# Two modulated layers: gated feed-forward, recurrent-pool mixing and gMLP mixing

A Trainium2 kernel in raw Bass, and a series of changes to it. Each change is traced through the code, then its result is given.

The sync engine streams weight tiles into four `w_raw` slots; the scalar engine copies each into `w_hi`, the vector engine puts the remainder into `w_lo`, and the tensor engine sums three products of high and low parts in PSUM. Norms pass through `tbuf` unit by unit: the vector engine scales, the scalar engine writes `xn_hi`, and the vector engine writes the remainder `xn_lo`. Beside this, Pool loads modulation weights into `m_raw`, scales them by `silu_c` and adds them into two `m_acc` slots, which the tensor engine reduces in `take_jobs`. The steps in `STEPS` are feed-forward, recurrent-pool and gMLP blocks, and buffers of successive parts share SBUF bytes. Explicit semaphores order everything between the engines.

## The inputs

The reference program's inputs, by name, type and shape:

~~~text
x: float32 [1, 256, 1024]
c: float32 [1, 1024]
ctx: float32 [1, 256, 1024]
c_ctx: float32 [1024]
mod_w: float32 [2, 1024, 9216]
mod_b: float32 [2, 9216]
norm_g: float32 [2, 3, 1024]
ffn_w1: float32 [2, 2, 1024, 2816]
ffn_w3: float32 [2, 2, 1024, 2816]
ffn_w2: float32 [2, 2, 2816, 1024]
ab_w_in: float32 [1, 1024, 4096]
pool_w: float32 [1, 4, 64, 64]
pool_scale: float32 [1, 256]
hgrn_lb: float32 [2, 2, 768]
hgrn_norm_g: float32 [1, 768]
ab_w_out: float32 [1, 1024, 1024]
gmlp_w_in: float32 [1, 1024, 2048]
gmlp_ln_g: float32 [1, 1024]
gmlp_ln_b: float32 [1, 1024]
gmlp_w_s: float32 [1, 8, 128, 128]
gmlp_b_s: float32 [1, 8, 128]
gmlp_w_out: float32 [1, 1024, 1024]
final_g: float32 [1024]
~~~

## The kernel

This version passes the check below. Parts that the changes do not touch are left out, as marked.

~~~python
from contextlib import ExitStack
from types import SimpleNamespace
import numpy as np
import concourse.bass as bass
from concourse import mybir
F32 = mybir.dt.float32
F32R = mybir.dt.float32r
U8 = mybir.dt.uint8
ALU = mybir.AluOpType
ACT = mybir.ActivationFunctionType
AX = mybir.AxisListType
P = 128
D = 1024
KC = D // P
LAT = 256
CTX = 256
BOTH = LAT + CTX
FF = 2816
NF = FF // P
NF_FIRST = 12
POOL_TILES = 2
HEADS = 6
DH = 128
D_HGRN = HEADS * DH
GRID_W = 64
PAD = 8
ROWS = LAT // GRID_W
RW = GRID_W + 2 * PAD
N_MOD = 9
GROUPS = 8
EPS = 1e-6
LEVELS = 8
SLOTS = 4
C_NORM, C_FINAL, C_LB, C_HG, C_PS, C_C, C_CC, N_PAR = 0, 48, 56, 80, 86, 88, 96, 104
def plan():
    steps, p, q, ev, nrm, unit = [], 0, 0, 0, 0, 0
    def ffn(layer, j, T, f0, nf, last):
        nonlocal p, q
        s = SimpleNamespace(kind="ffn", layer=layer, j=j, T=T, f0=f0, nf=nf, pA=p, pB=p + nf, q0=q, last=last)
        p += nf + nf // 2
        q += nf
        s.pEnd = p
        steps.append(s)
    def mix(kind, layer, n_in, n_out):
        nonlocal p
        steps.append(SimpleNamespace(kind=kind, layer=layer, pA=p, pB=p + n_in, pEnd=p + n_in + n_out))
        p += n_in + n_out
# ... lines 48 to 55 left out
STEPS, N_PAIRS = plan()
N_TILES = 2 * N_PAIRS
JOBS = [(0, v, m) for m in (2, 3, 4) for v in (0, 1)] + [(0, 0, m) for m in range(5, 9)] \
    + [(1, 0, m) for m in range(9)]
JOBS_AT = {"F0B": (0, 1), "F1A": (2, 3), "F1B": (4, 5), "AB": (6, 7), "ABout": (8, 9), "F3B": (10, 11),
           "F4B": (12, 13), "F4end": (14, 15), "Gout": (16, 17), "F6B": (18,)}
def build(nc, t):
    stack = ExitStack()
    with stack:
        _build(nc, t, stack)
def _build(nc, t, stack):
    def sb(name, shape, dt=F32, within=stack):
        return within.enter_context(nc.sbuf_tensor(name, shape, dt))
# ... lines 69 to 83 left out
    ones = sb("ones", [P, P])
    masks = sb("masks", [P, LEVELS, P], U8)
    inv_cnt = sb("inv_cnt", [P, POOL_TILES, GRID_W])
    par_rows = sb("par_rows", [P, P])
    mb_rows = sb("mb_rows", [P, 2, P])
    par = sb("par", [P, N_PAR])
    mod_b = sb("mod_b", [P, 2, N_MOD * KC])
    mods = sb("mods", [P, 3, N_MOD * KC])
    silu_c = sb("silu_c", [P, 2 * KC])
    lb_t = sb("lb_t", [P, 4, 2 * HEADS])
    lb = sb("lb", [P, 2 * HEADS])
    one_lb = sb("one_lb", [P, 2 * HEADS])
    eps = sb("eps", [P, 1])
    stat = sb("stat", [P, 8])
    part = ExitStack()
    xin = sb("xin", [P, 4, D], within=part)
    m_first = sb("m_first", [P, 8, D], within=part)
    part.close()
    part = ExitStack()
    h_hi = sb("h_hi", [P, NF_FIRST * BOTH], F32R, within=part)
    h_lo = sb("h_lo", [P, NF_FIRST * BOTH], F32R, within=part)
    part.close()
    part = ExitStack()
    Fg = sb("Fg", [P, 2, BOTH], within=part)
    Fb = sb("Fb", [P, 2 * BOTH], within=part)
    Kd = sb("Kd", [P, 2, 2, BOTH], within=part)
    Qd = sb("Qd", [P, 2, 2, LAT], within=part)
    Vd = sb("Vd", [P, 2, 4, DH], within=part)
    Am = sb("Am", [P, 2, P], within=part)
    Ax = sb("Ax", [P, 2, P], within=part)
# ... lines 114 to 134 left out
    bs = sb("bs", [P, D], within=part)
    sv = sb("sv", [P, 2, LAT], within=part)
    part.close()
    part = ExitStack()
    yT = sb("yT", [P, KC, LAT], within=part)
    yo = sb("yo", [P, 2, D], within=part)
    part.close()
    ps = stack.enter_context(nc.psum_tensor("ps", [P, 8, 512], F32))
    sem = SimpleNamespace()
    for name in (
        "consts params xin_full m_first_full0 m_first_full1 pool_w gm_in "
        "raw_full0 raw_full1 raw_full2 raw_full3 hi_done lo_done tile_used "
        "m_full0 m_full1 pool_seq acc_done mod_red mod_fin first_red "
        "dve act pe_x x_upd sq_done sq_used rms_done rstd_done t_done xhi_done xn_done "
        "silu_done gated hhi_done hlo_done "
        "ev_act ev_dve sig_done f_done v_done kq0_done gathered kq_upd k_final q_final lvl_done cp_done "
        "kt_done kt_copied s_done s_copied o_done o_copied oss_done orms_done o_scaled py_done pm_done g_sig "
        "u_done vt_done ln_a ln_d ws_t wsT_done sv_done sv_read y_done yt_done yo_done out_done"
    ).split():
        setattr_free(sem, name, stack.enter_context(nc.semaphore(name)))
    raw_full = [sem.raw_full0, sem.raw_full1, sem.raw_full2, sem.raw_full3]
    m_full = [sem.m_full0, sem.m_full1]
    def tok(T):
        return slice(0, T)
    def y_at(T, d):
        if T == BOTH:
            return ps[:, 4 + d if d < 4 else d - 4, :]
        return ps[:, 4 + d // 2, LAT * (d % 2):LAT * (d % 2) + LAT]
    def ssq_bank(T):
        return 4 if T == BOTH else 0
    def mod_cols(layer, ctx, m):
        row = 2 if layer else ctx
        return mods[:, row, m * KC:(m + 1) * KC]
    def h_at(buf, T, f):
        return buf[:, f * T:(f + 1) * T] if isinstance(f, int) else buf[:, bass.ds(f * T, T)]
    def ap3(buf, width, offset, *dims):
        return bass.AP(buf, offset, [[width, P], *[list(d) for d in dims]])
    def picked_k(par_, B, lat_only, ctx_only=False):
        n, off = (LAT if lat_only or ctx_only else BOTH), par_ * 2 * BOTH + (LAT if ctx_only else 0)
        return ap3(Kd, 4 * BOTH, off, (2 * B, n // (2 * B)), (BOTH + B, 2), (1, B))
    def picked_q(par_, B):
        return ap3(Qd, 4 * LAT, par_ * 2 * LAT, (2 * B, LAT // (2 * B)), (LAT + B, 2), (1, B))
    def blocks(B):
        return (Fg, 2 * BOTH, 0) if B == 1 else (Fb, 2 * BOTH, block_at(B))
    def block_at(B):
        at, b = 0, 2
        while b < B:
            at += 2 * BOTH // b
            b *= 2
        return at
    def other_k(B, ctx_only=False):
        buf, width, at = blocks(B)
        n = BOTH // B
        pairs, skip = (CTX // (2 * B), LAT // B) if ctx_only else (n // 2, 0)
        return ap3(buf, width, at + skip + 1, (2, pairs), (n - 1, 2), (0, B))
    def other_q(B):
        buf, width, at = blocks(B)
        n = BOTH // B
        return ap3(buf, width, at + n + 1, (2, LAT // B // 2), (-n - 1, 2), (0, B))
    def as3(ap, B):
        return ap.rearrange("p (n two b) -> p n two b", two=2, b=B)
    def in_pairs(e, p0, n, body):
        done = 0
        if n >= 4:
            with e.Fori(0, n // 2) as i:
                body(i * 2, p0 % 2)
                body(i * 2 + 1, (p0 + 1) % 2)
            done = n // 2 * 2
        for l in range(done, n):
            body(l, (p0 + l) % 2)
    block = stack.enter_context(nc.Block())
    @block.sync
    def _(sp):
        sp.dma_start(ident[:, :], t.ident).then_inc(sem.consts, 16)
        sp.dma_start(masks[:, :, :], t.masks).then_inc(sem.consts, 16)
        sp.dma_start(inv_cnt[:, :, :], t.inv_cnt).then_inc(sem.consts, 16)
        sp.dma_start(par_rows[0:N_PAR, :], t.params).then_inc(sem.params, 16)
        sp.dma_start(mb_rows[0:N_MOD * KC, :, :], t.mod_b.rearrange("l (r c) -> r l c", c=P)).then_inc(sem.params, 16)
        sp.dma_start(xin[:, 0:2, :], t.x.rearrange("(n p) d -> p n d", p=P)).then_inc(sem.xin_full, 16)
        sp.dma_start(xin[:, 2:4, :], t.ctx.rearrange("(n p) d -> p n d", p=P)).then_inc(sem.xin_full, 16)
        first = t.mod_w[0].rearrange("(k p) c -> p k c", p=P)
        for g in range(4):
            half = [sem.m_first_full0, sem.m_first_full1][g % 2]
            if g >= 2:
                sp.wait_ge(sem.first_red, g - 1)
            sp.dma_start(m_first[:, 4 * (g % 2):4 * (g % 2) + 4, :],
                         first[:, 4 * (g % 2):4 * (g % 2) + 4, (g // 2) * D:(g // 2 + 1) * D]).then_inc(half, 16)
        def load(n, slot, src, free=True):
            if free:
                sp.wait_ge(sem.hi_done, n - (SLOTS - 1))
                sp.wait_ge(sem.lo_done, n - (SLOTS - 1))
            dst = w_raw[:, slot, :]
            if len(src.shape) == 3:
                dst = dst.rearrange("p (k c) -> p k c", k=KC)
            sp.dma_start(dst, src).then_inc(raw_full[slot], 16)
        def cols(w, c):
            v = w.rearrange("(k p) c -> p k c", p=P)
            return v[:, :, c * P:(c + 1) * P] if isinstance(c, int) else v[:, :, bass.ds(c * P, P)]
        def rows(w, r):
            return w[r * P:(r + 1) * P, :] if isinstance(r, int) else w[bass.ds(r * P, P), :]
        for s in STEPS:
            if s.kind == "ffn":
                w1, w3, w2 = t.w1[s.layer, s.j], t.w3[s.layer, s.j], t.w2[s.layer, s.j]
                def up(l, parity, skip=0):
                    for j, w in enumerate((w1, w3)):
                        load(2 * (s.pA + skip + l) + j, 2 * parity + j, cols(w, l + (s.f0 + skip)), free=skip or s.pA)
                def down(l, parity):
                    for j in range(2):
                        load(2 * (s.pB + l) + j, 2 * parity + j, rows(w2, l * 2 + (s.f0 + j)))
# ... lines 244 to 250 left out
            elif s.kind == "ab":
# ... lines 252 to 256 left out
                for i, c in enumerate(tiles):
                    load(2 * s.pA + i, (2 * s.pA + i) % SLOTS, cols(t.ab_w_in, c))
                    if i == 1:
                        sp.wait_ge(sem.pool_w, 1)
                        for g in range(4):
                            r = 64 * (g % 2)
                            sp.dma_start(pw[r:r + 64, g // 2, r:r + 64], t.pool_w[g]).then_inc(sem.pool_w, 16)
                for i in range(KC):
                    load(2 * s.pB + i, (2 * s.pB + i) % SLOTS, rows(t.ab_w_out, i))
            else:
                sp.wait_ge(sem.tile_used, 2 * s.pA + SLOTS)
                sp.dma_start(ws[:, :, :], t.gmlp_w_s.rearrange("g p q -> p g q")).then_inc(sem.gm_in, 16)
                for dst, src in ((ln_g, t.gmlp_ln_g), (ln_b, t.gmlp_ln_b), (bs, t.gmlp_b_s)):
                    sp.dma_start(dst[:, :], src[None, :].to_broadcast((P, D))).then_inc(sem.gm_in, 16)
                in_pairs(sp, s.pA, 8, lambda l, parity: [
                    load(2 * (s.pA + l) + j, 2 * parity + j, cols(t.gmlp_w_in, l * 2 + j)) for j in range(2)])
                in_pairs(sp, s.pB, 4, lambda l, parity: [
                    load(2 * (s.pB + l) + j, 2 * parity + j, rows(t.gmlp_w_out, l * 2 + j)) for j in range(2)])
        for n in range(2):
            sp.wait_ge(sem.yo_done, n + 1)
            sp.dma_start(t.out[n * P:(n + 1) * P, :], yo[:, n, :]).then_inc(sem.out_done, 16)
        sp.wait_ge(sem.out_done, 32)
    @block.gpsimd
    def _(pool):
        pool.wait_ge(sem.act, 1)
        def load(w, col, kk, g):
            src = w.rearrange("(k p) c -> p k c", p=P)[:, 2 * kk:2 * kk + 2]
            src = src[:, :, col] if isinstance(col, slice) else src[:, :, bass.ds(col, D)]
            pool.dma_start(m_raw[:, kk % 2, :, :], src).then_inc(m_full[kk % 2], 16)
        def job(w, col, vec, j, slot):
            seq = j * (2 * KC - 2)
            pool.wait_ge(sem.acc_done, j + 1)
            pool.wait_ge(sem.act, 1)
            for kk in range(2):
                load(w, col, kk, 0)
            pool.wait_ge(sem.mod_red, j + 1)
            pool.wait_ge(sem.act, 1)
            n = 0
            for k in range(KC):
                if k % 2 == 0:
                    pool.wait_ge(m_full[(k // 2) % 2], (j * 2 + (k // 4) + 1) * 16)
                    pool.wait_ge(sem.act, 1)
                src = m_raw[:, (k // 2) % 2, k % 2, :]
                dst = m_acc[:, slot, :] if k == 0 else src
                nc.gpsimd.tensor_scalar(dst, src, silu_c[:, vec * KC + k:vec * KC + k + 1], 0.0,
                                        ALU.mult, ALU.add).then_inc(sem.pool_seq, 1)
                n += 1
                if k:
                    pool.wait_ge(sem.pool_seq, seq + n)
                    add = nc.gpsimd.tensor_tensor(m_acc[:, slot, :], m_acc[:, slot, :], src, ALU.add)
                    add.then_inc(sem.pool_seq if k < KC - 1 else sem.acc_done, 1)
                    n += 1
                if k in (1, 3):
                    pool.wait_ge(sem.pool_seq, seq + n)
                    pool.wait_ge(sem.act, 1)
                    load(w, col, k // 2 + 2, 0)
        def modules(layer, vecs, m0, n, j0):
            w = t.mod_w[layer]
            def two(i, j):
                if len(vecs) == 2:
                    for v in vecs:
                        job(w, (i + m0) * D, v, j + v, (j0 + v) % 2)
                else:
                    for r in range(2):
                        job(w, (i * 2 + (m0 + r)) * D, vecs[0], j + r, (j0 + r) % 2)
            rounds = n if len(vecs) == 2 else n // 2
            with pool.Fori(0, rounds) as i:
                two(i, i * 2 + j0)
            if rounds * 2 // len(vecs) < n:
                c = (m0 + n - 1) * D
                job(w, slice(c, c + D), vecs[0], j0 + n - 1, (j0 + n - 1) % 2)
        modules(0, (0, 1), 2, 3, 0)
        modules(0, (0,), 5, 4, 6)
        modules(1, (0,), 0, 9, 10)
    @block.scalar
    def _(act):
        def split(n, slot):
            act.wait_ge(raw_full[slot], raw_count(n, slot))
            act.wait_ge(sem.tile_used, n + 1)
            nc.scalar.activation(w_hi[:, slot, :], w_raw[:, slot, :], ACT.Copy).then_inc(sem.hi_done, 1)
        def split_next(l, p0, parity):
            for j in range(2):
                split((l + (p0 + 1)) * 2 + j, 2 * (1 - parity) + j)
        def publish(u, dst, bias=None):
            act.wait_ge(sem.t_done, u + 1)
            if bias is None:
                nc.scalar.activation(dst, tbuf[:, u % 3, :], ACT.Copy).then_inc(sem.xhi_done, 1)
            else:
                nc.scalar.activation(dst, tbuf[:, u % 3, :], ACT.Identity, bias=bias).then_inc(sem.xhi_done, 1)
        def norm(nrm, ev, T, shifts, u0):
            for d in range(KC):
                act.wait_ge(sem.x_upd, 8 * ev + d + 1)
                i = 8 * nrm + d
                if i >= 2:
                    act.wait_ge(sem.sq_used, i - 1)
                nc.scalar.activation(sq[:, d % 2, tok(T)], xT[:, d, tok(T)], ACT.Square).then_inc(sem.sq_done, 1)
            act.wait_ge(sem.sq_used, 8 * nrm + 8)
            nc.scalar.activation(rms[:, tok(T)], ps[:, ssq_bank(T), tok(T)], ACT.Sqrt, bias=eps[:, 0:1],
                                 scale=1.0 / D).then_inc(sem.rms_done, 1)
            if shifts is None:
                return
            for u, (k, c) in enumerate(norm_units(T)):
                publish(u0 + u, xn_hi[:, k, c * LAT:(c + 1) * LAT], shifts[c][:, k:k + 1])
# ... lines 360 to 365 left out
        for si, s in enumerate(STEPS):
# ... lines 367 to 370 left out
                def up(l, parity):
                    split_next(l, s.pA, parity)
                    act.wait_ge(sem.tile_used, (l + s.pA) * 2 + 1 + SLOTS)
                    act.wait_ge(sem.gated, l + (s.q0 + 1))
                    nc.scalar.activation(act_s[:, qpar(s, parity), tok(s.T)], ps[:, 2 * parity, tok(s.T)],
                                         ACT.Silu).then_inc(sem.silu_done, 1)
                    act.wait_ge(sem.gated, l + (s.q0 + 3))
                    nc.scalar.activation(h_at(h_hi, s.T, l), hm[:, qpar(s, parity), tok(s.T)],
                                         ACT.Copy).then_inc(sem.hhi_done, 1)
# ... lines 380 to 384 left out
            elif s.kind == "ab":
                norm(NRM[si], EV_BEFORE[si], BOTH, shift_of(mod_cols, 0, 3, BOTH), U0[si])
                def gathers(h):
                    for L in range(1, LEVELS + 1):
                        B = 1 << (L - 1)
                        act.wait_ge(sem.kq_upd, 16 * h + 2 * L - 1)
                        if h >= 1 and L == 1:
                            act.wait_ge(sem.lvl_done, 5 * h)
                        nc.scalar.activation(as3(Kc[:, L, :], B), picked_k(h % 2, B, True), ACT.Copy).then_inc(sem.gathered, 1)
                        act.wait_ge(sem.kq_upd, 16 * h + 2 * L)
                        nc.scalar.activation(as3(Qc[:, L, :], B), picked_q(h % 2, B), ACT.Copy).then_inc(sem.gathered, 1)
                def hp1(h):
                    act.wait_ge(sem.kt_done, h + 1)
                    nc.scalar.activation(kT[:, :, :], ps[:, 7, :].rearrange("p (a b) -> p a b", a=4), ACT.Copy).then_inc(sem.kt_copied, 1)
                    act.wait_ge(sem.s_done, h + 1)
                    nc.scalar.activation(Sd[:, :, :], ps[:, 7, 0:2 * DH].rearrange("p (a b) -> p a b", a=2), ACT.Copy).then_inc(sem.s_copied, 1)
                def hp2(h):
                    act.wait_ge(sem.o_done, h + 1)
                    nc.scalar.activation(osq, ps[:, 6, 0:LAT], ACT.Square)
                    nc.scalar.activation(Os[:, h, :], ps[:, 6, 0:LAT], ACT.Copy).then_inc(sem.o_copied, 1)
                    act.wait_ge(sem.oss_done, h + 1)
                    if h >= 1:
                        act.wait_ge(sem.o_scaled, h)
                    nc.scalar.activation(orms, ps[:, 7, 0:LAT], ACT.Sqrt, bias=eps[:, 0:1], scale=1.0 / DH).then_inc(sem.orms_done, 1)
                for p, what, h in AB_PAIRS:
                    par_ = (s.pA + p) % 2
# ... lines 411 to 451 left out
            else:
# ... lines 453 to 471 left out
                for n in range(2):
# ... lines 473 to 475 left out
                    act.wait_ge(sem.ln_a, 2 * n + 1)
                    nc.scalar.activation(stat[:, 3:4], stat[:, 2:3], ACT.Sqrt, bias=eps[:, 0:1], scale=1.0 / D).then_inc(sem.ln_a, 1)
                for g in range(GROUPS):
                    publish(U0[si] + 8 + g, xn_hi[:, g, 0:LAT])
# ... lines 480 to 482 left out
    def _(dve):
        chain = [0]
        def link(ins):
            chain[0] += 1
            ins.then_inc(sem.dve, 1)
            dve.wait_ge(sem.dve, chain[0])
        def split(n, slot):
            dve.wait_ge(sem.hi_done, n + 1)
            nc.vector.tensor_tensor(w_lo[:, slot, :], w_raw[:, slot, :], w_hi[:, slot, :].bitcast(F32),
                                    ALU.subtract).then_inc(sem.lo_done, 1)
        def split_next(l, p0, parity):
            for j in range(2):
                split((l + (p0 + 1)) * 2 + j, 2 * (1 - parity) + j)
        def slot_read(u):
            if u >= 3:
                dve.wait_ge(sem.xn_done, u - 2)
        def publish(u, dst_hi, dst_lo, bias=None):
            dve.wait_ge(sem.xhi_done, u + 1)
            hi = dst_hi.bitcast(F32)
            if bias is None:
                ins = nc.vector.tensor_tensor(dst_lo, tbuf[:, u % 3, :], hi, ALU.subtract)
            else:
                ins = nc.vector.scalar_tensor_tensor(out=dst_lo, in0=tbuf[:, u % 3, :], scalar=bias, in1=hi,
                                                     op0=ALU.add, op1=ALU.subtract)
            ins.then_inc(sem.xn_done, 1)
        def norm(nrm, T, scales, shifts, u0):
            dve.wait_ge(sem.rms_done, nrm + 1)
            nc.vector.reciprocal(rstd[:, tok(T)], rms[:, tok(T)]).then_inc(sem.rstd_done, 1)
            dve.wait_ge(sem.rstd_done, nrm + 1)
            if scales is None:
                for k in range(KC):
                    nc.vector.scalar_tensor_tensor(out=yT[:, k, :], in0=xT[:, k, 0:LAT], scalar=par[:, C_FINAL + k:C_FINAL + k + 1],
                                                   in1=rstd[:, 0:LAT], op0=ALU.mult, op1=ALU.mult).then_inc(sem.y_done, 1)
                return
            units = norm_units(T)
            def scaled(u):
                k, c = units[u]
                slot_read(u0 + u)
                nc.vector.scalar_tensor_tensor(out=tbuf[:, (u0 + u) % 3, :], in0=xT[:, k, c * LAT:(c + 1) * LAT],
                                               scalar=scales[c][:, k:k + 1], in1=rstd[:, c * LAT:(c + 1) * LAT],
                                               op0=ALU.mult, op1=ALU.mult).then_inc(sem.t_done, 1)
            scaled(0)
            for u, (k, c) in enumerate(units):
                if u + 1 < len(units):
                    scaled(u + 1)
                cc = slice(c * LAT, (c + 1) * LAT)
                publish(u0 + u, xn_hi[:, k, cc], xn_lo[:, k, cc], shifts[c][:, k:k + 1])
        def finish_mod(row, m, src, n=KC):
            layer = 1 if row == 2 else 0
            dst = mods[:, row, m * KC:(m + 1) * KC]
            ins = nc.vector.tensor_tensor(dst, src, mod_b[:, layer, m * KC:(m + 1) * KC], ALU.add)
            if m % 3 == 1:
                link(ins)
                g = C_NORM + (layer * 3 + m // 3) * KC
                ins = nc.vector.scalar_tensor_tensor(out=dst, in0=dst, scalar=1.0, in1=par[:, g:g + KC],
                                                     op0=ALU.add, op1=ALU.mult)
            elif m in (2, 8):
# ... lines 540 to 542 left out
        def take_jobs(at):
            for j in JOBS_AT[at]:
                layer, vec, m = JOBS[j]
                dve.wait_ge(sem.mod_red, j + 3)
                link(finish_mod(2 if layer else vec, m, ps[:, 7, 0:KC]))
                nc.vector.tensor_copy(stat[:, 7:8], eps[:, 0:1]).then_inc(sem.mod_fin, 1)
        def evict(ev, T, tiles, gates):
            dve.wait_ge(sem.tile_used, tiles + SLOTS)
            for d in range(KC):
                y = y_at(T, d)
                for c in range(T // LAT):
                    cc = slice(c * LAT, (c + 1) * LAT)
                    ins = nc.vector.scalar_tensor_tensor(out=xT[:, d, cc], in0=y if T == LAT else y[:, cc],
                                                         scalar=gates[c][:, d:d + 1], in1=xT[:, d, cc],
                                                         op0=ALU.mult, op1=ALU.add)
                ins.then_inc(sem.x_upd, 1)
        nc.vector.memset(ones[:, :], 1.0)
        link(nc.vector.memset(eps[:, :], EPS))
        for s_, n_ in ((sem.tile_used, SLOTS), (sem.gated, 2), (sem.mod_red, 2), (sem.acc_done, 1)):
            dve.sem_inc(s_, n_)
        dve.wait_ge(sem.pe_x, 1)
        nc.vector.tensor_copy(par[:, :], ps[:, 0, 0:N_PAR])
        link(nc.vector.tensor_copy(mod_b[:, :, :], ps[:, 0, P:P + 2 * P].rearrange("p (a b) -> p a b", a=2)[:, :, 0:N_MOD * KC]))
        assert chain[0] == DVE_PARAMS
        L0, L1 = par[:, C_LB:C_LB + 12], par[:, C_LB + 12:C_LB + 24]
        link(nc.vector.tensor_tensor(lb_t[:, 2, :], L0, L1, ALU.max))
        nc.vector.tensor_tensor(lb_t[:, 0, :], L0, lb_t[:, 2, :], ALU.subtract)
        link(nc.vector.tensor_tensor(lb_t[:, 1, :], L1, lb_t[:, 2, :], ALU.subtract))
        assert chain[0] == DVE_LB
        for k in range(KC):
            dve.wait_ge(sem.pe_x, 2 + k)
            nc.vector.tensor_copy(xT[:, k, :], ps[:, X_BANKS[k % 4], :]).then_inc(sem.x_upd, 1)
        dve.wait_ge(sem.act, 2)
        link(nc.vector.tensor_tensor(lb_t[:, 2, :], lb_t[:, 0, :], lb_t[:, 1, :], ALU.add))
# ... lines 577 to 580 left out
        split(1, 1)
        dve.wait_ge(sem.first_red, 4)
        sums = ps[:, 5, 0:4 * KC].rearrange("p (c two) -> p two c", two=2)
        for m in range(2):
            for v in range(2):
                link(finish_mod(v, m, sums[:, v, m * KC:(m + 1) * KC]))
        nc.vector.tensor_copy(stat[:, 7:8], eps[:, 0:1]).then_inc(sem.mod_fin, 1)
        for si, s in enumerate(STEPS):
            if s.kind == "ffn":
# ... lines 590 to 592 left out
                def up(l, parity):
# ... lines 594 to 601 left out
                    nc.vector.tensor_tensor(h_at(h_lo, s.T, l), hm[:, qp, tok(s.T)], h_at(h_hi, s.T, l).bitcast(F32),
                                            ALU.subtract).then_inc(sem.hlo_done, 1)
                in_pairs(dve, s.pA, s.nf, up)
                take_jobs(f"F{si}B")
# ... lines 606 to 612 left out
            elif s.kind == "ab":
# ... lines 614 to 617 left out
                def updates(h):
                    hp = h % 2
                    for L in range(1, LEVELS):
                        B = 1 << (L - 1)
# ... lines 622 to 633 left out
                    B = P
# ... lines 635 to 656 left out
                def hp2(h):
                    dve.wait_ge(sem.orms_done, h + 1)
                    link(nc.vector.reciprocal(orstd, orms))
                    dve.wait_ge(sem.o_copied, h + 1)
                    nc.vector.scalar_tensor_tensor(out=Os[:, h, :], in0=Os[:, h, :], scalar=par[:, C_HG + h:C_HG + h + 1],
                                                   in1=orstd, op0=ALU.mult, op1=ALU.mult).then_inc(sem.o_scaled, 1)
                for p, what, h in AB_PAIRS:
# ... lines 664 to 676 left out
                    elif what == "fb":
                        hp = h % 2
                        for j in range(2):
# ... lines 680 to 685 left out
                            ins = nc.vector.tensor_scalar(Kd[:, hp, j, :], Fg[:, j, :], -1.0, 1.0, ALU.mult, ALU.add)
                            ins.then_inc(sem.f_done, 1)
                        dve.wait_ge(sem.f_done, 2 * h + 2)
                        nc.vector.tensor_copy(stat[:, 7:8], eps[:, 0:1]).then_inc(sem.ev_dve, 1)
# ... lines 690 to 704 left out
                    else:
                        for j, bank in enumerate((a, b)):
                            dve.wait_ge(sem.g_sig, HEADS + h + j + 1)
                            ins = nc.vector.tensor_tensor(Gs[:, h + j, :], ps[:, bank, 0:LAT], hm[:, j, 0:LAT], ALU.mult)
                            if j:
                                ins.then_inc(sem.ev_dve, 1)
                    if what == "fb" and h >= 1:
                        hp1(h - 1)
# ... lines 713 to 723 left out
                def mixed(c):
                    slot_read(u0 + c)
                    if c < POOL_TILES:
                        ins = nc.vector.tensor_scalar(tbuf[:, (u0 + c) % 3, :], ps[:, 7, c * LAT:(c + 1) * LAT],
                                                      par[:, C_PS + c:C_PS + c + 1], None, ALU.mult)
                    else:
                        ins = nc.vector.tensor_tensor(tbuf[:, (u0 + c) % 3, :], Os[:, c - 2, :], Gs[:, c - 2, :], ALU.mult)
                    ins.then_inc(sem.t_done, 1)
                mixed(0)
                for c in range(KC):
# ... lines 734 to 739 left out
            else:
# ... lines 741 to 755 left out
                def gated(g):
                    dve.wait_ge(sem.sv_done, g + 1)
                    slot_read(u0 + g)
                    bias = ap3(bs, D, g * P, (0, 2), (1, P))
                    link(nc.vector.tensor_tensor(sv[:, g % 2, :].rearrange("p (a b) -> p a b", a=2),
                                                 ps[:, 4 + g % 2, 0:LAT].rearrange("p (a b) -> p a b", a=2), bias, ALU.add))
                    nc.vector.tensor_tensor(tbuf[:, (u0 + g) % 3, :], sv[:, g % 2, :], Ug[:, g, :], ALU.mult).then_inc(sem.t_done, 1)
                dve.wait_ge(sem.tile_used, 2 * s.pB + SLOTS)
                gated(0)
# ... lines 765 to 776 left out
    def _(pe):
        def product(out, st_hi, st_lo, mv_hi, mv_lo, start, stop, shared=False):
            nc.tensor.matmul(out, st_lo, mv_hi, start=start, stop=False, skip_group_check=shared)
            nc.tensor.matmul(out, st_hi, mv_lo, start=False, stop=False, skip_group_check=shared)
            return nc.tensor.matmul(out, st_hi, mv_hi, start=False, stop=stop, skip_group_check=shared)
        def tile_ready(n):
            pe.wait_ge(sem.hi_done, n + 1)
            pe.wait_ge(sem.lo_done, n + 1)
        def project(n, slot, T, c0=0, xn0=None):
            tile_ready(n)
            for k in range(KC):
                if xn0 is not None:
                    pe.wait_ge(sem.xn_done, xn0 + (k + 1) * (T // LAT))
                w = slice(k * P, (k + 1) * P)
                last = product(ps[:, slot, 0:T], w_hi[:, slot, w], w_lo[:, slot, w],
                               xn_hi[:, k, 0:T], xn_lo[:, k, 0:T], k == 0, k == KC - 1)
            last.then_inc(sem.tile_used, 1)
        def project_tokens(n, slot, tiles):
            tile_ready(n)
            for i in range(tiles):
                x = slice(i * P, (i + 1) * P)
                for k in range(KC):
                    w = slice(k * P, (k + 1) * P)
                    last = product(ps[:, slot, x], xn_hi[:, k, x], xn_lo[:, k, x],
                                   w_hi[:, slot, w], w_lo[:, slot, w], k == 0, k == KC - 1)
            last.then_inc(sem.tile_used, 1)
        def down(n, slot, T, hi, lo, start, stop):
            tile_ready(n)
            for d in range(KC):
                w = slice(d * P, (d + 1) * P)
                last = product(y_at(T, d), w_hi[:, slot, w], w_lo[:, slot, w], hi, lo,
                               start and (T == BOTH or d % 2 == 0), stop, shared=True)
            last.then_inc(sem.tile_used, 1)
        def norm(nrm, T):
            for d in range(KC):
                pe.wait_ge(sem.sq_done, 8 * nrm + d + 1)
                mm = nc.tensor.matmul(ps[:, ssq_bank(T), tok(T)], ones[:, :], sq[:, d % 2, tok(T)],
                                      start=(d == 0), stop=(d == KC - 1))
                mm.then_inc(sem.sq_used, 1)
        def take_jobs(at):
            for j in JOBS_AT[at]:
                pe.wait_ge(sem.acc_done, j + 2)
                pe.wait_ge(sem.mod_fin, j + 1)
                for c in range(KC):
                    mm = nc.tensor.matmul(ps[:, 7, c:c + 1], m_acc[:, j % 2, c * P:(c + 1) * P], ones[:, 0:1],
                                          start=True, stop=True)
                mm.then_inc(sem.mod_red, 1)
            pe.wait_ge(sem.mod_fin, j + 2)
        pe.wait_ge(sem.consts, 48)
        pe.wait_ge(sem.params, 32)
        pe.wait_ge(sem.dve, 1)
        nc.tensor.transpose(ps[:, 0, 0:N_PAR], par_rows[0:N_PAR, :], ident[0:N_PAR, 0:N_PAR])
        R = N_MOD * KC
        for l in range(2):
            mm = nc.tensor.transpose(ps[:, 0, P + l * P:P + l * P + R], mb_rows[0:R, l, :], ident[0:R, 0:R])
        mm.then_inc(sem.pe_x, 1)
        pe.wait_ge(sem.xin_full, 32)
        for k in range(KC):
            if k >= 4:
                pe.wait_ge(sem.x_upd, k - 3)
            for n in range(4):
                mm = nc.tensor.transpose(ps[:, X_BANKS[k % 4], n * P:(n + 1) * P], xin[:, n, k * P:(k + 1) * P], ident[:, :])
            mm.then_inc(sem.pe_x, 1)
        pe.wait_ge(sem.act, 1)
        for g in range(4):
            pe.wait_ge([sem.m_first_full0, sem.m_first_full1][g % 2], 16 * (g // 2 + 1))
            for kk in range(4):
                k = 4 * (g % 2) + kk
                for c in range(KC):
                    col = 2 * ((g // 2) * KC + c)
                    mm = nc.tensor.matmul(ps[:, 5, col:col + 2], m_first[:, k, c * P:(c + 1) * P], silu_c[:, k:2 * KC:KC],
                                          start=(g == 0 and kk == 0 and c == 0), stop=(k == KC - 1), skip_group_check=True)
            mm.then_inc(sem.first_red, 1)
        for si, s in enumerate(STEPS):
            if s.kind == "ffn":
                if si != 1:
                    norm(NRM[si], s.T)
                else:
                    pe.wait_ge(sem.x_upd, 8 * EV[0] + 8)
                    take_jobs("F1A")
                pe.wait_ge(sem.gated, s.q0 + 2)
# ... lines 858 to 860 left out
                def up(l, parity):
                    pe.wait_ge(sem.gated, l + (s.q0 + 2))
                    for j in range(2):
                        project((l + (s.pA + 1)) * 2 + j, 2 * parity + j, s.T)
# ... lines 865 to 868 left out
                def add(l, parity, start=False, stop=False, skip=0):
                    for j in range(2):
                        f = (l + skip) * 2 + j
                        pe.wait_ge(sem.hlo_done, f + (s.q0 + 1))
                        down((l + (s.pB + skip)) * 2 + j, 2 * parity + j, s.T, h_at(h_hi, s.T, f), h_at(h_lo, s.T, f),
                             start and j == 0, stop and j == 1)
# ... lines 875 to 880 left out
            elif s.kind == "ab":
                norm(NRM[si], BOTH)
                pe.wait_ge(sem.x_upd, 8 * EV[1] + 8)
                take_jobs("AB")
                pe.wait_ge(sem.xn_done, U0[si] + 16)
                def hp1(h):
                    hp = h % 2
                    for b in range(5):
# ... lines 889 to 900 left out
                        else:
                            for n in range(2):
                                mm = nc.tensor.matmul(ps[:, 4 + i % 2, n * P:(n + 1) * P], Kc[:, LEVELS, n * P:(n + 1) * P],
                                                      Qc[:, LEVELS, (1 - n) * P:(2 - n) * P], start=True, stop=True)
                        mm.then_inc(sem.lvl_done, 1)
                    pe.wait_ge(sem.k_final, h + 1)
                    if h >= 1:
                        pe.wait_ge(sem.orms_done, h)
                    for d in range(2):
                        for n in range(2):
                            mm = nc.tensor.transpose(ps[:, 7, (2 * d + n) * P:(2 * d + n + 1) * P],
                                                     Kd[:, hp, d, LAT + n * P:LAT + (n + 1) * P], ident[:, :])
                    mm.then_inc(sem.kt_done, 1)
                    pe.wait_ge(sem.kt_copied, h + 1)
                    pe.wait_ge(sem.v_done, h + 1)
                    for d in range(2):
                        for n in range(2):
                            mm = nc.tensor.matmul(ps[:, 7, d * DH:(d + 1) * DH], kT[:, 2 * d + n, :], Vd[:, hp, 2 + n, :],
                                                  start=(n == 0), stop=(n == 1))
                    mm.then_inc(sem.s_done, 1)
                def hp2(h):
                    hp = h % 2
# ... lines 923 to 930 left out
                    for n in range(2):
                        x, y = slice(n * P, (n + 1) * P), slice((1 - n) * P, (2 - n) * P)
                        nc.tensor.matmul(o[:, x], Vd[:, hp, n, :], Am[:, n, :], start=False, stop=False, skip_group_check=True)
                        mm = nc.tensor.matmul(o[:, y], Vd[:, hp, n, :], Ax[:, n, :], start=False, stop=(n == 1), skip_group_check=True)
                    mm.then_inc(sem.o_done, 1)
                    pe.wait_ge(sem.o_copied, h + 1)
                    nc.tensor.matmul(ps[:, 7, 0:LAT], ones[:, :], osq, start=True, stop=True).then_inc(sem.oss_done, 1)
                for p, what, h in AB_PAIRS:
                    par_ = (s.pA + p) % 2
# ... lines 940 to 962 left out
                for c in range(POOL_TILES):
                    mm = nc.tensor.matmul(ps[:, 7, c * LAT:(c + 1) * LAT], pw[:, c, :], py[:, c, :], start=True, stop=True)
                mm.then_inc(sem.pm_done, 1)
                pe.wait_ge(sem.xn_done, U0[si] + 16 + KC)
                take_jobs("ABout")
                for c in range(KC):
                    down(2 * s.pB + c, (2 * s.pB + c) % SLOTS, LAT, xn_hi[:, c, 0:LAT], xn_lo[:, c, 0:LAT], c == 0, c == KC - 1)
            else:
                norm(NRM[si], LAT)
                pe.wait_ge(sem.gm_in, 64)
                for g in range(GROUPS):
                    mm = nc.tensor.transpose(ps[:, 6 + g // 4, (g % 4) * P:(g % 4 + 1) * P], ws[:, g, :], ident[:, :])
                mm.then_inc(sem.ws_t, 1)
                pe.wait_ge(sem.xn_done, U0[si] + 8)
                for p in range(8):
# ... lines 978 to 987 left out
                for g in range(GROUPS):
                    if g >= 2:
                        pe.wait_ge(sem.t_done, U0[si] + 8 + g - 1)
                    for n in range(2):
                        mm = nc.tensor.matmul(ps[:, 4 + g % 2, n * P:(n + 1) * P], Vt[:, n, g * P:(g + 1) * P], wsT[:, g, :],
                                              start=True, stop=True)
                    mm.then_inc(sem.sv_done, 1)
                pe.wait_ge(sem.xn_done, U0[si] + 16)
                take_jobs("Gout")
# ... lines 997 to 999 left out
        for k in range(KC):
            pe.wait_ge(sem.y_done, k + 1)
            for n in range(2):
                mm = nc.tensor.transpose(ps[:, 1 + 2 * n + k // 4, (k % 4) * P:(k % 4 + 1) * P], yT[:, k, n * P:(n + 1) * P], ident[:, :])
                if k == KC - 1:
                    mm.then_inc(sem.yt_done, 1)
EV = {0: 1, 1: 2, 2: 3, 3: 4, 4: 5, 5: 6, 6: 7}
EV_BEFORE = {0: 0, 2: 2, 3: 3, 4: 4, 5: 5, 6: 6}
NRM = {0: 0, 2: 1, 3: 2, 4: 3, 5: 4, 6: 5, 7: 6}
U0 = {0: 0, 1: 16, 2: 16, 3: 40, 4: 48, 5: 56, 6: 72}
X_BANKS = (1, 2, 3, 6)
DVE_PARAMS, DVE_LB = 2, 4
AB_PAIRS = [(0, "pool", 0)] + [(1 + 2 * h + i, ("fb", "qv")[i], h) for h in range(HEADS) for i in range(2)] \
    + [(13 + i, "g", 2 * i) for i in range(3)]
def setattr_free(space, name, value):
    space.__dict__[name] = value
def norm_units(T):
    return [(k, c) for k in range(KC) for c in range(T // LAT)]
def shift_of(mod_cols, layer, m, T):
    return [mod_cols(layer, c, m) for c in range(T // LAT)]
def raw_count(n, slot):
    return (n - slot) * (16 // SLOTS) + 16
def qpar(s, parity):
    return parity
def rows_of(xp, c):
    return xp[:, c, :].rearrange("p (r w) -> p r w", r=ROWS)[:, :, PAD:PAD + GRID_W]
def pool_windows(nc, dve, link, xp, xs, py, inv_cnt, sem):
    for c in range(POOL_TILES):
# ... lines 1028 to 1030 left out
        for i in range(4):
# ... lines 1032 to 1036 left out
            if width in windows:
# ... lines 1038 to 1045 left out
                link(nc.vector.tensor_tensor(out, full, cnt, ALU.mult))
                last = nc.vector.tensor_tensor(out, out, rows_of(xp, c)[q], ALU.subtract)
                link(last)
                if width == windows[1]:
                    break
    nc.vector.tensor_copy(py[:, 0, 0:1], py[:, 0, 0:1]).then_inc(sem.py_done, 1)
    dve.wait_ge(sem.py_done, 1)
    nc.vector.tensor_copy(py[:, 0, 0:1], py[:, 0, 0:1]).then_inc(sem.ev_dve, 1)
def take_jobs_after(pe, take_jobs, sem, EV_, si):
    pe.wait_ge(sem.x_upd, 8 * EV_[si] + 8)
    take_jobs("F4end")
def constants():
    i, j = np.arange(P)[:, None], np.arange(P)[None, :]
    masks = np.zeros((P, LEVELS, P), np.uint8)
    masks[:, 0] = i == j
    for L in range(1, LEVELS):
        B = 1 << (L - 1)
        masks[:, L] = (i // (2 * B) == j // (2 * B)) & (i // B != j // B)
    inv = np.zeros((P, POOL_TILES, GRID_W), np.float32)
    pos = np.arange(GRID_W)
    for g, w in enumerate((2, 4, 8, 16)):
        lo, hi = np.clip(pos - w // 2, 0, GRID_W), np.clip(pos - w // 2 + w, 0, GRID_W)
        inv[64 * (g % 2):64 * (g % 2) + 64, g // 2] = 1.0 / (hi - lo)
    return {"ident": np.eye(P, dtype=np.float32), "masks": masks, "inv_cnt": inv}
def kernel(x, c, ctx, c_ctx, mod_w, mod_b, norm_g, ffn_w1, ffn_w3, ffn_w2, ab_w_in, pool_w, pool_scale,
           hgrn_lb, hgrn_norm_g, ab_w_out, gmlp_w_in, gmlp_ln_g, gmlp_ln_b, gmlp_w_s, gmlp_b_s,
# ... lines 1072 to 1074 left out
    def flat(a, *shape):
        return np.ascontiguousarray(np.asarray(a).reshape(shape))
    params = np.concatenate([np.asarray(a).reshape(-1, P) for a in
                             (norm_g, final_g, hgrn_lb, hgrn_norm_g, pool_scale, c, c_ctx)])
# ... lines 1079 to 1087 left out
    for name, a in arrays.items():
        t.__dict__[name] = nc.dram_tensor(f"in_{name}", a.shape, mybir.dt.from_np(a.dtype), kind="ExternalInput").ap()
    t.out = nc.dram_tensor("out_y", (LAT, D), F32, kind="ExternalOutput").ap()
# ... lines 1091 to 1094 left out
~~~

## The check

Each version is built for the chip and then run in the instruction-level simulator with its race detector on. The run must end, and the outputs must be finite and agree with the reference within bounds. A version can fail by a data race (a PSUM bank conflict among them), a semaphore race, a deadlock, NaN or inf, wrong values, a read of memory that it has not written, or a refusal by the build. The simulator fills memory that was never written with NaN and refuses most reads of bytes that still belong to an earlier tile.

## Change 1, to the kernel above

~~~diff
--- before.py
+++ after.py
@@ -98,6 +98,7 @@
     part = ExitStack()
     xin = sb("xin", [P, 4, D], within=part)
     m_first = sb("m_first", [P, 8, D], within=part)
+    masks_in = sb("masks_in", [P, LEVELS, P], within=part)
     part.close()
     part = ExitStack()
     h_hi = sb("h_hi", [P, NF_FIRST * BOTH], F32R, within=part)
@@ -144,7 +145,7 @@
     for name in (
         "consts params xin_full m_first_full0 m_first_full1 pool_w gm_in "
         "raw_full0 raw_full1 raw_full2 raw_full3 hi_done lo_done tile_used "
-        "m_full0 m_full1 pool_seq acc_done mod_red mod_fin first_red "
+        "m_full0 m_full1 pool_seq pool_held acc_done mod_red mod_fin first_red "
         "dve act pe_x x_upd sq_done sq_used rms_done rstd_done t_done xhi_done xn_done "
         "silu_done gated hhi_done hlo_done "
         "ev_act ev_dve sig_done f_done v_done kq0_done gathered kq_upd k_final q_final lvl_done cp_done "
@@ -206,7 +207,7 @@
     @block.sync
     def _(sp):
         sp.dma_start(ident[:, :], t.ident).then_inc(sem.consts, 16)
-        sp.dma_start(masks[:, :, :], t.masks).then_inc(sem.consts, 16)
+        sp.dma_start(masks_in[:, :, :], t.masks).then_inc(sem.consts, 16)
         sp.dma_start(inv_cnt[:, :, :], t.inv_cnt).then_inc(sem.consts, 16)
         sp.dma_start(par_rows[0:N_PAR, :], t.params).then_inc(sem.params, 16)
         sp.dma_start(mb_rows[0:N_MOD * KC, :, :], t.mod_b.rearrange("l (r c) -> r l c", c=P)).then_inc(sem.params, 16)
@@ -286,7 +287,7 @@
         def job(w, col, vec, j, slot):
             seq = j * (2 * KC - 2)
             pool.wait_ge(sem.acc_done, j + 1)
-            pool.wait_ge(sem.act, 1)
+            pool.sem_inc(sem.pool_held, 1)
             for kk in range(2):
                 load(w, col, kk, 0)
             pool.wait_ge(sem.mod_red, j + 1)
@@ -295,7 +296,7 @@
             for k in range(KC):
                 if k % 2 == 0:
                     pool.wait_ge(m_full[(k // 2) % 2], (j * 2 + (k // 4) + 1) * 16)
-                    pool.wait_ge(sem.act, 1)
+                    pool.sem_inc(sem.pool_held, 1)
                 src = m_raw[:, (k // 2) % 2, k % 2, :]
                 dst = m_acc[:, slot, :] if k == 0 else src
                 nc.gpsimd.tensor_scalar(dst, src, silu_c[:, vec * KC + k:vec * KC + k + 1], 0.0,
@@ -308,7 +309,7 @@
                     n += 1
                 if k in (1, 3):
                     pool.wait_ge(sem.pool_seq, seq + n)
-                    pool.wait_ge(sem.act, 1)
+                    pool.sem_inc(sem.pool_held, 1)
                     load(w, col, k // 2 + 2, 0)
         def modules(layer, vecs, m0, n, j0):
             w = t.mod_w[layer]
@@ -560,6 +561,8 @@
         link(nc.vector.memset(eps[:, :], EPS))
         for s_, n_ in ((sem.tile_used, SLOTS), (sem.gated, 2), (sem.mod_red, 2), (sem.acc_done, 1)):
             dve.sem_inc(s_, n_)
+        dve.wait_ge(sem.consts, 48)
+        nc.vector.tensor_copy(masks[:, :, :], masks_in[:, :, :])
         dve.wait_ge(sem.pe_x, 1)
         nc.vector.tensor_copy(par[:, :], ps[:, 0, 0:N_PAR])
         link(nc.vector.tensor_copy(mod_b[:, :, :], ps[:, 0, P:P + 2 * P].rearrange("p (a b) -> p a b", a=2)[:, :, 0:N_MOD * KC]))
@@ -1056,7 +1059,7 @@
     take_jobs("F4end")
 def constants():
     i, j = np.arange(P)[:, None], np.arange(P)[None, :]
-    masks = np.zeros((P, LEVELS, P), np.uint8)
+    masks = np.zeros((P, LEVELS, P), np.float32)
     masks[:, 0] = i == j
     for L in range(1, LEVELS):
         B = 1 << (L - 1)
~~~

The change stages the masks as float32 in masks_in, lets the vector engine convert them into masks, and replaces three Pool waits on sem.act in job by increments of pool_held. Two things are to be checked: whether the bytes of masks_in stay untouched from their DMA until the copy into masks has read them, and whether the remaining waits in job order every m_raw load and silu_c read.

`masks_in` takes 8 × 128 × 4 = 4,096 bytes per partition behind `xin` and `m_first`, 16,384 + 32,768 = 49,152 bytes. The next part's `h_hi` and `h_lo` take 2 × 24,576 = 49,152 bytes and end where `masks_in` begins. Its DMA is one of three that raise `consts` to 48, none behind a wait, and `dve.wait_ge(sem.consts, 48)` precedes the copy. The ab step, whose part comes next, opens on the scalar engine with a wait for `x_upd` at 17. The first eight counts come from `xT` copies queued behind the mask copy on VectorE, a strict FIFO by the Trainium skill's PSUM page. The bytes stay intact, and 0.0 and 1.0 convert exactly.

`pool.wait_ge(sem.act, 1)` still heads the Pool stream, ahead of every `silu_c` read. The first two loads of a job wait for `acc_done` at j + 1, raised by the previous job's last add. The refills wait for `pool_seq` at seq + 3 and seq + 7, after all reads of their half. `m_full` gates each read of a load, so both orders stand.

Verdict: it passes the check.

Result: the version passed the check.

## Change 2, on top of change 1

~~~diff
--- before.py
+++ after.py
@@ -291,7 +291,6 @@
             for kk in range(2):
                 load(w, col, kk, 0)
             pool.wait_ge(sem.mod_red, j + 1)
-            pool.wait_ge(sem.act, 1)
             n = 0
             for k in range(KC):
                 if k % 2 == 0:
@@ -818,7 +817,7 @@
                 mm.then_inc(sem.sq_used, 1)
         def take_jobs(at):
             for j in JOBS_AT[at]:
-                pe.wait_ge(sem.acc_done, j + 2)
+                pe.wait_ge(sem.acc_done, j + 1)
                 pe.wait_ge(sem.mod_fin, j + 1)
                 for c in range(KC):
                     mm = nc.tensor.matmul(ps[:, 7, c:c + 1], m_acc[:, j % 2, c * P:(c + 1) * P], ones[:, 0:1],
@@ -838,9 +837,10 @@
             if k >= 4:
                 pe.wait_ge(sem.x_upd, k - 3)
             for n in range(4):
-                mm = nc.tensor.transpose(ps[:, X_BANKS[k % 4], n * P:(n + 1) * P], xin[:, n, k * P:(k + 1) * P], ident[:, :])
+                mm = nc.tensor.transpose(ps[:, 1 + k % 4, n * P:(n + 1) * P], xin[:, n, k * P:(k + 1) * P], ident[:, :])
             mm.then_inc(sem.pe_x, 1)
         pe.wait_ge(sem.act, 1)
+        pe.wait_ge(sem.x_upd, 5)
         for g in range(4):
             pe.wait_ge([sem.m_first_full0, sem.m_first_full1][g % 2], 16 * (g // 2 + 1))
             for kk in range(4):
~~~

The change drops a sem.act wait in job, lowers the acc_done wait in take_jobs to j + 1, transposes xin into banks 1 to 4, and adds an x_upd wait. Two things are to be checked: whether the acc_done wait holds the matmuls until job j has finished m_acc, and whether each copy into xT reads the bank that the transposes for that k wrote.

`acc_done` starts at 1 through `dve.sem_inc`, and each Pool job adds 1 with its last add. A value of j + 1 counts jobs 0 to j - 1; job j itself brings j + 2. For j = 0 the new wait is met by the initial 1, and `mod_fin` comes from the vector engine, so `m_acc` can be read unfinished. This is a real fault, but every `take_jobs` call lies in the loop over `STEPS`, behind `pe.wait_ge(sem.x_upd, 5)`.

For k = 3 the transposes write bank 1 + 3 = 4 and raise `pe_x` to 5. The vector engine waits for 2 + 3 = 5 and copies `ps[:, X_BANKS[k % 4], :]`; with `X_BANKS = (1, 2, 3, 6)` that is bank 6.

Until this copy brings `x_upd` to 4, the tensor engine stands before its k = 7 transposes, having written only banks 0 to 4. Bank 6 is therefore read unwritten at the fourth copy, before `x_upd` can reach 5. On a chip `xT[:, 3, :]` would receive stale contents.

Verdict: it reads memory that it has not written, or goes out of bounds.

Result: the version read memory that it had not written, or went out of bounds.

~~~text
RuntimeError: Attempt to read data for psum tensor ps (id: 1) accessed memory that's uninitialized
~~~

## Change 3, to the kernel above

~~~diff
--- before.py
+++ after.py
@@ -500,9 +500,9 @@
             dve.wait_ge(sem.xhi_done, u + 1)
             hi = dst_hi.bitcast(F32)
             if bias is None:
-                ins = nc.vector.tensor_tensor(dst_lo, tbuf[:, u % 3, :], hi, ALU.subtract)
+                ins = nc.vector.tensor_tensor(dst_lo, tbuf[:, u % 2, :], hi, ALU.subtract)
             else:
-                ins = nc.vector.scalar_tensor_tensor(out=dst_lo, in0=tbuf[:, u % 3, :], scalar=bias, in1=hi,
+                ins = nc.vector.scalar_tensor_tensor(out=dst_lo, in0=tbuf[:, u % 2, :], scalar=bias, in1=hi,
                                                      op0=ALU.add, op1=ALU.subtract)
             ins.then_inc(sem.xn_done, 1)
         def norm(nrm, T, scales, shifts, u0):
@@ -517,8 +517,7 @@
             units = norm_units(T)
             def scaled(u):
                 k, c = units[u]
-                slot_read(u0 + u)
-                nc.vector.scalar_tensor_tensor(out=tbuf[:, (u0 + u) % 3, :], in0=xT[:, k, c * LAT:(c + 1) * LAT],
+                nc.vector.scalar_tensor_tensor(out=tbuf[:, (u0 + u) % 2, :], in0=xT[:, k, c * LAT:(c + 1) * LAT],
                                                scalar=scales[c][:, k:k + 1], in1=rstd[:, c * LAT:(c + 1) * LAT],
                                                op0=ALU.mult, op1=ALU.mult).then_inc(sem.t_done, 1)
             scaled(0)
~~~

The change makes the vector engine's norm and publish index tbuf modulo 2 instead of 3 and drops the slot_read call from scaled. Two things are to be checked: whether both publish functions read, for each unit, the tbuf slot that scaled, mixed or gated wrote for it, and whether scaled overwrites a tbuf slot only after all reads of that slot's earlier unit have finished.

`scaled` now writes unit u0 + u to slot (u0 + u) % 2, and the vector `publish` reads u % 2, while the scalar engine's `publish` still reads `tbuf[:, u % 3, :]`. With `U0[0]` = 0, units 0 and 1 use slots 0 and 1 on both sides. `scaled(2)` writes slot 0 and raises `t_done` to 3; the scalar engine, waiting for u + 1 = 3, reads slot 2. In step 0 `scaled` reaches only slots 0 and 1, and `mixed` and `gated` belong to the later ab and gMLP steps. Slot 2 is therefore read unwritten at unit 2; a chip would put stale bytes into `xn_hi`.

`scaled(2)` reuses slot 0 behind the vector `publish(0)`, whose `xhi_done` wait shows that the scalar read has ended; but `publish(0)` itself reads slot 0 too, and with `slot_read` gone no wait on `xn_done` shows that this read has finished. The reuse also fails against the scalar engine at unit 3: the scalar engine reads slot 0 for unit 3, while `scaled(4)`, held by no later count than `xhi_done` at 3, writes it. That race is a further fault, met later because unit 2 comes first in the scalar engine's queue.

Verdict: it reads memory that it has not written, or goes out of bounds.

Result: the version read memory that it had not written, or went out of bounds.

~~~text
RuntimeError: Attempt to read data for sbuf tensor tbuf (id: 17) accessed memory that's uninitialized
~~~
